# A change to a kernel

A Trainium2 kernel in raw Bass. Each change is traced through the code before it is run; then its result is given, and at the end why.

## The inputs

From the reference program:

~~~python
D_MODEL = 1024
BATCH = 1
SEQ = 512
DEPTH = 1
SB_HEADS = 16
SB_HEAD_DIM = 64
SB_WIDTH = SB_HEADS * SB_HEAD_DIM
RET_HEADS = 4
RET_QK_DIM = 256
RET_V_DIM = 2 * RET_QK_DIM
RET_QK_WIDTH = RET_HEADS * RET_QK_DIM
RET_V_WIDTH = RET_HEADS * RET_V_DIM
N_BRANCH = 2
BLOCK = 128
D_FF = -(-8 * D_MODEL // (3 * 256)) * 256
ROPE_BASE = 10000.0
EPS = 1e-6
N_MOD = 6
IN_SPLITS = (SB_WIDTH, 2 * SB_WIDTH, 3 * SB_WIDTH,
             3 * SB_WIDTH + RET_QK_WIDTH,
             3 * SB_WIDTH + 2 * RET_QK_WIDTH,
             3 * SB_WIDTH + 2 * RET_QK_WIDTH + RET_V_WIDTH,
             3 * SB_WIDTH + 2 * RET_QK_WIDTH + 2 * RET_V_WIDTH)
IN_WIDTH = 3 * SB_WIDTH + 2 * RET_QK_WIDTH + 2 * RET_V_WIDTH + N_BRANCH * D_MODEL
CHUNK = 64
D_MIX = D_MODEL
A_HEADS = 8
A_HEAD_DIM = 64
A_WIDTH = A_HEADS * A_HEAD_DIM
IDX_HEADS = 8
IDX_DIM = 32
TOPK_MAX = 256
B_HEADS = 4
B_KEY_DIM = 64
B_VAL_DIM = 128
B_WIDTH = B_HEADS * B_VAL_DIM
B_KEY_WIDTH = B_HEADS * B_KEY_DIM
def setup_inputs(seed=0):
    out = dict(first_inputs(seed))
    for name, value in second_inputs(seed + 1).items():
        if name != "x":
            out[name + "_2"] = value
    return out
def setup_inputs(seed=0):
    import zlib
    import numpy as np
    out = dict(_drawn_inputs(seed))
    spreads = {}
    factors = {'g_norm1': 2.819,
     'b_branch': 8.0,
     'g_norm2': 2.822,
     'b_gate_2': 8.0,
     'gla_norm_2': 6.794,
     'rel_bias_2': 3.732,
     'norm_ffn_2': 3.945,
     'norm_final_2': 2.834}
    for name, (base, spread) in spreads.items():
        noise = np.random.default_rng([zlib.crc32(name.encode()), seed]).standard_normal(out[name].shape)
        drawn = base * np.exp(spread * noise) if base else spread * noise
        out[name] = jnp.asarray(drawn.astype(out[name].dtype))
    for name, factor in factors.items():
        out[name] = (out[name] * factor).astype(out[name].dtype)
    return out
~~~

## The kernel

This version passes the check below. Parts that the changes do not touch are left out, as marked.

~~~python
import math
from contextlib import ExitStack
import numpy as np
import concourse.bass as bass
from concourse import mybir
F32 = mybir.dt.float32
F32R = mybir.dt.float32r
ALU = mybir.AluOpType
ACTF = mybir.ActivationFunctionType
P = 128
S = 512
D = 1024
# ... lines 13 to 25 left out
WHERE = {(hh, i): (n, off) for n, (_, secs) in enumerate(PATS) for hh, i, off in secs}
# ... lines 27 to 31 left out
ITEMS = [(pr, i) for pr in range(4) for i in range(4)]
# ... lines 33 to 42 left out
def constants():
# ... lines 44 to 52 left out
    lg = np.log(1.0 - 2.0 ** (-5.0 - np.arange(4)))
    dist = np.arange(S)[None, :] - s
    decay = np.stack([np.where(dist >= 0, np.exp(np.maximum(dist, 0) * g), 0.0) / 16.0 for g in lg], 1)
# ... lines 56 to 61 left out
class Plan:
    RINGS = {"G": (0, 1, 2), "Z": (3, 4), "C": (5, 6), "O": (7,)}
# ... lines 64 to 72 left out
    def emit(self, name, *at):
        self.counts[name] = self.counts.get(name, 0) + 1
        self.nth[(name, *at)] = self.counts[name]
        self.order.append((name, *at))
# ... lines 77 to 90 left out
    def give(self, key):
        self.busy.remove(self.bank[key][0])
# ... lines 93 to 116 left out
    def due(self):
        for x in list(self.later):
            if x[0] <= 0:
                self.later.remove(x)
# ... lines 121 to 136 left out
    def job(self, b, half, fn, x=None, lo="pool", by="c", last=None, ada=None, **more):
        self.jobs.append({"b": b, "half": half, "fn": fn, "x": x, "lo": lo, "by": by, "ada": ada,
                          "last": (half == 1) if last is None else last, "x0": 0, "n": KT, "parts": 1,
                          "first": True, "stop": True, "g": [], **more})
    def stage(self, rate=0):
        self.entries += [(n, rate) for n in range(len([e for e in self.entries if e[1] is not None]), len(self.jobs))]
# ... lines 143 to 152 left out
    def prep(self, n):
# ... lines 154 to 159 left out
        if j["ada"] is not None:
# ... lines 161 to 164 left out
    def parts(self, n):
# ... lines 166 to 170 left out
        if j["last"] and "row" not in j:
# ... lines 172 to 185 left out
    def prepare(self, last):
        while self.ahead <= min(last, len(self.jobs) - 1):
            self.prep(self.ahead)
            self.ahead += 1
    def run(self):
        for what, rate in self.entries:
            if rate is None:
# ... lines 193 to 197 left out
            if self.jobs[what]["ada"] is None:
# ... lines 199 to 201 left out
def make_plan():
    p = Plan()
    emit, take, give, do, stage = p.emit, p.take, p.give, p.do, p.stage
    def simple(kind, *at, after=None):
        def fn(n):
            take("G", ("gemm", n, 0), 0)
# ... lines 208 to 218 left out
    def ada_job(a):
        def fn(n):
            for _ in p.jobs[n]["steps"]:
# ... lines 222 to 226 left out
    def ada(a):
        p.job(p.block("w_ada", a * 256), 0, ada_job(a), last=True, ada=a)
# ... lines 229 to 236 left out
    def turn_x1(ks):
        for k in ks:
            take("G", ("xt", k))
# ... lines 240 to 246 left out
    def first_ada(k):
        def fn(n):
# ... lines 249 to 251 left out
            for i, _ in enumerate(p.jobs[n]["steps"]):
# ... lines 253 to 268 left out
    def first_job(k):
        def fn(n):
# ... lines 271 to 275 left out
            p.busy.remove(4)
# ... lines 277 to 289 left out
    for k in range(KT):
        b = p.block(None, 0, src=[("w_ada", 0, k * P, P), ("w_ada", P, D + k * P, P)])
        p.job(b, 0, first_ada(k), last=True, ada=k, loads=1, lead=min(2, 15 - 2 * k))
        p.job(None, 0, first_job(k), x="h1", x0=k, n=1, first=k == 0, stop=k == KT - 1, row=k, lead=min(2, 14 - 2 * k))
    stage()
    def attend(pr):
# ... lines 296 to 303 left out
        def rest(m):
            for _ in range(m):
                yield
# ... lines 307 to 313 left out
        yield from rest(3)
        emit("sba", pr, 1)
        yield from rest(2)
        emit("sba", pr, 2)
        scores(1)
        yield from rest(2)
        emit("sbr", pr, 1)
        yield from rest(2)
# ... lines 322 to 326 left out
        yield from turned(1)
# ... lines 328 to 330 left out
        yield from rest(2)
        yield from turned(2)
# ... lines 333 to 336 left out
        yield from turned(0)
        yield from rest(2)
        emit("sbr", pr, 4)
        yield from rest(2)
        yield from turned(3)
        yield from rest(3)
        yield from turned(4)
        yield from rest(2)
# ... lines 345 to 354 left out
    def v_after(pr):
        def turn():
            take("G", ("sbvt", pr))
            emit("sbvt", pr)
            give(("sbvt", pr))
            p.known.add(("v", pr))
        p.later.append([1, turn])
# ... lines 362 to 377 left out
    def rot_job(what, hh, half):
        def fn(n):
            take("G", ("gemm", n, 0), 0)
# ... lines 381 to 388 left out
    def rv_after(hh, d):
        def turn():
            take("Z", ("rvt", hh, d))
            emit("rvt", hh, d)
            give(("rvt", hh, d))
            p.known.add(("rv", hh, d))
        p.later.append([1, turn])
# ... lines 396 to 400 left out
    def spread(key, n, pause=0):
        emit("sprd", key, n)
        p.of["sprd", key] = p.counts["sprd"]
        for _ in range(pause):
            yield
        emit("sprdm", key)
    def retain(hh):
# ... lines 408 to 423 left out
        yield from spread(("r", hh), 512, pause=6)
# ... lines 425 to 436 left out
    def pret_job(hh, f):
        def fn(n):
            if f == 0:
                p.need(("or", hh))
            for e in range(2):
                take("G", ("gemm", n, e), 0)
# ... lines 443 to 473 left out
    for hh in range(3):
# ... lines 475 to 506 left out
    def out_job(f):
        def fn(n):
# ... lines 509 to 511 left out
            take("G", ("gemm", n, 0), 0)
# ... lines 513 to 523 left out
    def setup2():
        emit("bias_load")
        for _ in range(24):
# ... lines 527 to 533 left out
        for hh in range(8):
            for _ in range(20):
                yield
            emit("bias_copy", hh)
    def norm2():
        p.flush()
        for _ in spread("n2", D):
# ... lines 541 to 553 left out
    def ffn(tag, x, wa, wu, u0, wd, lo, tokens):
        held = []
        def au_job(which, t, key, trio):
            def fn(n):
                if trio is None:
                    take("G", ("gemm", n, 0), 0)
                    p.gemm(n)
                elif trio == 0:
                    for m in range(n, n + 3):
                        take("G", ("gemm", m, 0), 0)
# ... lines 564 to 585 left out
        def down_job(lot, f, x0, first, stop):
            def fn(n):
                key = ("down", lot, f)
                if first:
                    take("G", key, 0)
# ... lines 591 to 624 left out
        for lot, (f0, nf) in enumerate(((0, FA), (FA, FT - FA))):
# ... lines 626 to 643 left out
            else:
                for ch in range(2):
                    for x0 in range(0, nf, 4):
                        kn = min(4, nf - x0)
                        b = p.block(wd, ch * 512, cols=512, k0=f0 + x0, kn=kn)
                        for hf in range(kn // 2):
                            y0 = x0 + 2 * hf
                            p.job(b, hf, tok_job(lot, ch, y0, y0 == 0, y0 + 2 == nf), x=("f" + tag, lot), x0=y0, n=2,
                                  first=y0 == 0, stop=y0 + 2 == nf, by="k", last=hf == kn // 2 - 1, lo=lo)
            stage(0)
    ffn("a", "hn2", "w_ffn_in", "w_ffn_in", FT * P, "w_ffn_out", "dve", False)
    def factors3():
# ... lines 656 to 659 left out
        yield from spread("n3", D, pause=7)
# ... lines 661 to 665 left out
        yield from spread("n3x", D, pause=7)
# ... lines 667 to 676 left out
    def fm(c0, kind, keys, w="w_in_2", after=None, **more):
        b = p.block(w, c0, **more)
        for half, key in enumerate(keys):
            def fn(n, key=key):
                take("G", ("gemm", n, 0), 0)
# ... lines 682 to 689 left out
    def turn_after(name, e):
        def turn():
            take("G", ("tmt", name, e))
            emit("tmt", name, e)
            give(("tmt", name, e))
            p.known.add((name, e))
        p.later.append([1, turn])
    def misc_after(name, e):
        if name == "MI":
            def turn():
                take("Z", "wit")
                emit("wit")
                give("wit")
                p.fore.append(select())
            p.later.append([1, turn])
    def select():
        for i in (1, 2, 3):
            for hh in range(9):
                if hh < 8:
                    if hh % 2 == 0:
                        while p.busy & set(p.RINGS["Z"]):
                            yield
                        for e in range(2):
                            take("Z", ("idx", i, hh + e))
                        emit("idx2", i, hh)
                    emit("idx", i, hh)
                    give(("idx", i, hh))
                if hh:
                    emit("score", i, hh - 1)
                if hh % 2:
                    yield
                    yield
            emit("limit", i)
            for n in range(16):
                emit("best", i, n)
                yield
            emit("chosen", i)
            yield
    fm(1536, "fm", [("QI", 0), ("QI", 1)])
    fm(0, "fm", [("KI", 0), ("MI", 0)], after=misc_after,
       src=[("w_in_2", 32 * r, 1792, 32) for r in range(4)] + [("w_in_2", 128, 2856, 32), ("w_in_2", 160, 1824, 96)])
    stage(1.5)
    fm(1832, "fm", [("GQ", 0), ("GQ", 1)])
    fm(2088, "fm", [("GK", 0), ("GK", 1)])
    for e in range(2):
# ... lines 735 to 757 stand in the diff
            yield
            emit("gg", r)
            yield
            emit("gh", r)
            yield
            emit("gi", r)
            yield
        for r in range(2):
            for cc in range(2):
                take("C", ("kv", r, cc))
                emit("kv", r, cc)
            yield
            emit("st", r)
            give(("kv", r, 0))
            give(("kv", r, 1))
            yield
            for hh in range(2):
                hd = 2 * r + hh
                take("Z", ("gs", hd))
                emit("gs", hd)
                give(("gs", hd))
                yield
                take("C", ("go", hd))
                emit("go", hd)
                yield
                emit("gsq", hd)
                give(("go", hd))
                yield
                take("O", ("g", hd), 2)
                emit("gsum", hd)
                yield from spread(("g", hd), P, pause=5)
                yield
                while ("silu", hd) not in p.known:
# ... lines 791 to 805 stand in the diff
    def silu_after(hd):
        def silu():
            emit("gate_silu", hd)
            p.known.add(("silu", hd))
        p.later.append([1, silu])
    for e in range(2):
        fm(256 * e, "fm", [("QA", 2 * e), ("QA", 2 * e + 1)])
    for e in range(2):
        fm(2872 + 256 * e, "gate", [(2 * e,), (2 * e + 1,)], after=silu_after)
    for e in range(2):
        fm(512 + 256 * e, "fm", [("KA", 2 * e), ("KA", 2 * e + 1)])
    stage(1.1)
    do(p.finish)
    pend = []
    def attn():
        def wanted(n, lag):
            return 0 <= n - lag < len(ITEMS)
        def logits(n):
            pr, i = ITEMS[n]
            if i == 0 and pr + 1 < 4:
                for hh in range(2):
                    emit("bias_row", 2 * pr + 2 + hh)
            for hh in range(2):
                take("Z", ("al", n, hh))
            emit("al", n)
        def turned(n):
            for hh in range(2):
                take("C", ("at", n, hh))
            emit("at", n)
        def values(n):
            pr, i = ITEMS[n]
            if i == 0:
                take("O", ("avo", pr), 0)
            emit("av", n)
            if i == 3:
                emit("avw", pr)
                give(("avo", pr))
                if "h_free" in p.known:
                    p.split("h4", pr, "dve" if pr == 3 else "pool")
# ... lines 845 to 854 stand in the diff
            if wanted(n, 1):
                emit("ae", n - 1)
            yield
            if wanted(n, 2):
                turned(n - 2)
            if n and wanted(n + 1, 0):
                emit("lg", n + 1)
            if wanted(n, 2):
                emit("ac", n - 2)
                for hh in range(2):
                    give(("at", n - 2, hh))
            if wanted(n, 0):
                emit("ag", n)
# ... lines 868 to 873 stand in the diff
                values(n - 3)
            if wanted(n, 1):
                emit("as", n - 1)
            yield
    def split_go(hd):
        p.split("h4", 4 + hd, "dve")
        emit("gos", hd)
    def start_attn():
        p.fore.append(attn())
        for hd in range(4):
            p.later.append([hd, lambda hd=hd: split_go(hd)])
    do(start_attn)
    for e in range(2):
        fm(1024 + 256 * e, "tm", [("VA", 2 * e), ("VA", 2 * e + 1)], after=turn_after)
    stage(0.97)
    def h_free():
        p.known.add("h_free")
        p.mark("h4")
        for pr in pend:
            p.split("h4", pr, "pool")
            emit("qas", pr)
    do(h_free)
    def out2_job(f2, k0):
        def fn(n):
            for e in range(2):
                f = f2 + e
                take("G", ("gemm", n, e), 0)
                p.gemm(n, e)
                if k0 == 0:
                    p.split("h5", f, "dve")
                p.of["out2", k0, f] = n, e
                emit("out2", k0, f, n, e)
                give(("gemm", n, e))
                if k0 == 0:
# ... lines 908 to 918 left out
    def turn_x():
        for _ in range(6):
            yield
        p.flush()
        yield from spread("n4", D, pause=10)
# ... lines 924 to 926 left out
        for k in range(KT):
            for _ in range(8):
# ... lines 929 to 932 left out
    def norm4():
        p.mark("last")
# ... lines 935 to 945 left out
a_sq v_sq pe_sum v_a2 v_n2 v_m1 v_extra v_x3 v_sc v_best a_gb v_gc a_gd v_gd a_ge p_gf a_gg p_gh a_gh p_gi
# ... lines 947 to 951 left out
    def wait_ge(self, name, value):
        if value > self.seen.get(name, 0):
            self.seen[name] = value
            self.eng.wait_ge(self.sems[name], value)
def program(nc, a, out, scratch):
    p = make_plan()
    nth, bank, jobs, of, marks = p.nth, p.bank, p.jobs, p.of, p.marks
    by_no = {j["no"]: j for j in jobs if j["ada"] is None}
# ... lines 960 to 962 left out
    with base:
# ... lines 964 to 968 left out
        TMP = [sb(f"tmp{i}", [P, S]) for i in range(8)]
# ... lines 970 to 989 left out
        vw = [(cell(4), cell(4)) for _ in range(2)]
# ... lines 991 to 1031 left out
        with ExitStack() as ph:
# ... lines 1033 to 1043 left out
            LG = [sb(f"lg{i}", [P, S], ctx=ph) for i in range(5)] + [KI]
# ... lines 1045 to 1049 left out
            with ExitStack() as ph1:
                GQ = sb("GQ", [P, 2, S], ctx=ph1)
                GK = sb("GK", [P, 2, S], ctx=ph1)
# ... lines 1053 to 1064 left out
        V, A_, G, T = nc.vector, nc.scalar, nc.gpsimd, nc.tensor
# ... lines 1066 to 1118 left out
        def fm_of(name, e):
            if name == "KI" or name == "MI":
                return {"KI": KI, "MI": MI}[name][:, :], 1.0
            tile = {"QI": QI, "GQ": GQ, "GK": GK, "QA": QA, "KA": KA}[name]
            return tile[:, e, :], 0.125 if name in ("GQ", "QA") else 1.0
        def in_tokens(tile):
            return tile[:, :].rearrange("p (i c) -> p i c", i=4)
        def free(eng, key):
            b, _, t = bank[key]
# ... lines 1128 to 1130 left out
        def filled(eng, key, more=0):
            b, f, _ = bank[key]
# ... lines 1133 to 1143 left out
        def emptied(eng, key):
            b, _, t = bank[key]
# ... lines 1146 to 1168 left out
        def sync(eng):
# ... lines 1170 to 1194 left out
            def bias_row(hh):
# ... lines 1196 to 1210 left out
            mine = {"setup": setup, "load": load, "row_load": row_load, "bias_load": bias_load, "bias_row": bias_row, "last_row": last_row, "end": end}
# ... lines 1212 to 1214 left out
        def tensor(eng):
# ... lines 1216 to 1238 left out
            def first(n):
                j = jobs[n]
                k = j["x0"]
                _, hi, lo = weights(j)
# ... lines 1243 to 1254 left out
            def job_k(n, part, k):
# ... lines 1256 to 1259 left out
                _, hi, lo = weights(j)
# ... lines 1261 to 1268 left out
                last = k == j["n"] - 1
                t = T.matmul(ps, wl, xh, start=False, stop=j["stop"] and last)
                if last:
                    t.then_inc(s["gemm"], 1)
            def job_tokens(n, lot, ch, kk, i):
# ... lines 1274 to 1278 left out
                _, hi, lo = weights(j)
# ... lines 1280 to 1290 left out
            def turn(key, src):
                zb = free(pe, key)
                for i in range(4):
                    t = T.transpose(zb[:, i * P:(i + 1) * P], src[:, i * P:(i + 1) * P], ident[:, :])
                t.then_inc(fill(key), 1)
            def sbvt(pr):
                emptied(pe, of_job("sbv", pr))
                turn(("sbvt", pr), TMP[4 + pr % 2])
# ... lines 1299 to 1310 left out
            def sbt(pr, n):
                pe.wait_ge("sbr", 2 * nth["sbr", pr, n])
                turn(("sbt", pr, n), ZS[n])
# ... lines 1314 to 1326 left out
            def rvt(hh, d):
                emptied(pe, of_job("rv", hh, d))
                turn(("rvt", hh, d), TMP[2 + d % 2])
# ... lines 1330 to 1375 left out
            def sums(which):
# ... lines 1377 to 1379 left out
                for g, (acc, _) in enumerate(SQS[which]):
                    for i in range(4):
                        T.matmul(ob[:, 4 * g + i:4 * g + i + 1], acc[:, i * P:(i + 1) * P], one, start=g == 0 and i == 0, stop=False, skip_group_check=True)
                pe.wait_ge("a_sq", squared(which, KT - 1))
                for g, (_, tt) in enumerate(SQS[which]):
                    for i in range(4):
                        t = T.matmul(ob[:, 4 * g + i:4 * g + i + 1], tt[:, i * P:(i + 1) * P], one, start=False,
                                     stop=i == 3 and g == len(SQS[which]) - 1, skip_group_check=True)
                t.then_inc(s["pe_sum"], 1)
            def bias():
                zb, cb = free(pe, "bias0"), free(pe, "bias1")
                for n in range(2):
                    pe.wait_ge(f"d_oh{n}", 16)
                T.matmul(zb[0:8, :], few[0:32, :], one_hot[0:32, 0:512], start=True, stop=True).then_inc(fill("bias0"), 1)
                T.matmul(cb[0:8, 0:128], few[0:32, :], one_hot[0:32, 512:640], start=True, stop=True).then_inc(fill("bias1"), 1)
            def wit():
                emptied(pe, of_job("fm", "MI", 0))
                turn("wit", MI)
            def tmt(name, e):
                emptied(pe, of_job("tm", name, e))
                turn(("tmt", name, e), TMP[2 + e % 2])
            def idx2(i, h0):
                w = P * (i + 1)
                emptied(pe, of_job("fm", "QI", 0))
                emptied(pe, of_job("fm", "QI", 1))
                emptied(pe, of_job("fm", "KI", 0))
                zb = [free(pe, ("idx", i, h0 + e)) for e in range(2)]
                for e in range(2):
                    hh, r0 = h0 + e, 32 * ((h0 + e) % 4)
                    T.matmul(zb[e][:, 0:w], QI[r0:r0 + 32, hh // 4, i * P:(i + 1) * P], KI[r0:r0 + 32, 0:w],
                             start=True, stop=True).then_inc(fill(("idx", i, hh)), 1)
            def ga(r):
                pe.wait_ge("d_wu", 16)
                emptied(pe, of_job("fm", "MI", 0))
                zb = free(pe, ("ga", r))
# ... lines 1415 to 1421 stand in the diff
                for e in range(4):
                    emptied(pe, ("tmt", "GV", e))
                cb = free(pe, ("kv", r, cc))
                for parity in range(2):
                    if parity:
                        pe.wait_ge("kv_even", 2 * r + cc + 1)
                    for ch in range(4 * cc + parity, 4 * cc + n, 2):
                        b0 = 64 * parity
                        for hh in range(2):
                            hd = 2 * r + hh
                            t = T.matmul(cb[64 * hh:64 * hh + 64, (ch % 4) * P:(ch % 4 + 1) * P],
                                         KD[b0:b0 + 64, r, ch // 2, 64 * hh:64 * hh + 64],
                                         GV[b0:b0 + 64, ch // 2, hd * P:(hd + 1) * P], start=True, stop=True)
                    t.then_inc(fill(("kv", r, cc)) if parity else s["kv_even"], 1)
            def gs(hd):
                r, lo = hd // 2, 64 * (hd % 2)
                pe.wait_ge("p_gh", r + 1)
                pe.wait_ge("p_gi", r + 1)
                zb = free(pe, ("gs", hd))
                for i in range(4):
                    t = T.matmul(zb[:, i * P:(i + 1) * P], GK[lo:lo + 64, r, i * P:(i + 1) * P],
                                 GQ[lo:lo + 64, r, i * P:(i + 1) * P], start=True, stop=True)
                t.then_inc(fill(("gs", hd)), 1)
            def go(hd):
                r, lo = hd // 2, 64 * (hd % 2)
                emptied(pe, ("gs", hd))
                cb = free(pe, ("go", hd))
                for i in range(4):
                    T.matmul(cb[:, i * P:(i + 1) * P], GV[:, i, hd * P:(hd + 1) * P], TMP[4][:, i * P:(i + 1) * P],
                             start=i == 0, stop=False, skip_group_check=True)
                emptied(pe, ("kv", r, 1))
                for ch in range(1, 8):
                    t = T.matmul(cb[:, ch * 64:(ch + 1) * 64], state(ch - 1)[lo:lo + 64, :], GQ[lo:lo + 64, r, ch * 64:(ch + 1) * 64],
                                 start=False, stop=ch == 7, skip_group_check=True)
# ... lines 1456 to 1485 left out
            def xo(k):
                emptied(pe, of_job("out2", 0, k))
                turn(("xo", k), XR[:, k, :])
            mine = {"setup": setup, "adasum": adasum, "xt": xt, "first": first, "k": job_k, "tk": job_tokens, "sbvt": sbvt, "sbz": sbz, "sbt": sbt,
                    "sbo": sbo, "rvt": rvt, "rs": rs, "rvv": rvv, "rsum": rsum, "gsum": gsum, "sprdm": sprdm, "x2t": x2t,
                    "sums": sums, "bias": bias, "wit": wit, "tmt": tmt, "idx2": idx2, "ga": ga, "gt": gt, "kv": kv, "gs": gs,
# ... lines 1492 to 1501 left out
        def vector(eng):
# ... lines 1503 to 1522 left out
            def ada(n, k):
                b = next(j["b"] for j in jobs if j["ada"] == n)
                view = STG[b % 3][:, :].rearrange("p (k c) -> p k c", k=KT)
                acc, last = ada_sum(n), ada_sum(n)
                if n < 8:
                    acc = BANK[bank["ada_acc"][0]][:, 256 * (n % 2):256 * (n % 2) + 256]
                    if k < KT - 1:
                        last = acc
                if k == 0:
# ... lines 1532 to 1535 left out
                    V.tensor_scalar(last, view[:, 0, :], cact[:, 0:1], None, ALU.mult).then_inc(s["ada"], 1)
                else:
                    ve.wait_ge("ada", 8 * n + k)
                    V.scalar_tensor_tensor(last, view[:, k, :], cact[:, k:k + 1], acc, ALU.mult, ALU.add).then_inc(s["ada"], 1)
# ... lines 1540 to 1566 left out
            def sbr(pr, n):
# ... lines 1568 to 1570 left out
                for _, i, off in PATS[n][1]:
# ... lines 1572 to 1739 left out
            def fm(name, e, n):
                dst, scale = fm_of(name, e)
                gb = product(ve, n)
                emptied(ve, "n3")
                V.scalar_tensor_tensor(dst, gb[:, :], scale, RT[:, :], ALU.mult, ALU.mult).then_inc(empty(("gemm", n, 0)), 1)
            def gate(hd, n):
                gb = product(ve, n)
                V.tensor_tensor(LG[hd][:, :], gb[:, :], RT[:, :], ALU.mult).then_inc(empty(("gemm", n, 0)), 1)
            def wit():
                zv = in_tokens(filled(ve, "wit"))[:, :, 32:40]
                V.tensor_scalar(WI[:, :, :], zv, 8.0 ** -0.5, None, ALU.mult).then_inc(empty("wit"), 1)
            def sw_of(i):
                return SW[:, OFF[i]:OFF[i] + P * (i + 1)]
            def score(i, hh):
                n = nth["score", i, hh]
                sw, tt, wc = sw_of(i), TMP[n % 2][:, 0:P * (i + 1)], WI[:, i, hh:hh + 1]
                emptied(ve, ("idx", i, hh))
                if hh == 0:
                    emptied(ve, "wit")
                    V.tensor_scalar(sw, tt, wc, None, ALU.mult).then_inc(s["v_sc"], 1)
                else:
                    ve.wait_ge("v_sc", n - 1)
                    V.scalar_tensor_tensor(sw, tt, wc, sw, ALU.mult, ALU.add).then_inc(s["v_sc"], 1)
            def limit(i):
                w = P * (i + 1)
                ve.wait_ge("v_sc", 8 * i)
                V.memset(sw_of(i)[0:64, w - 64:w], NEG).then_inc(s["v_best"], 1)
            def best(i, n):
                c = 34 * (i - 1) + 2 * n + 1
                ve.wait_ge("v_best", c)
                V.max(top8, sw_of(i)).then_inc(s["v_best"], 1)
                ve.wait_ge("v_best", c + 1)
                V.match_replace(sw_of(i), top8, sw_of(i), GONE).then_inc(s["v_best"], 1)
            def chosen(i):
# ... lines 1774 to 1787 stand in the diff
                zb = filled(ve, ("gt", r))
                V.tensor_copy(KD[:, r, :, :], in_tokens(zb)).then_inc(empty(("gt", r)), 1)
            def st(r):
                cb = filled(ve, ("kv", r, 0))
# ... lines 1792 to 1797 stand in the diff
                        emptied(ve, ("kv", r, 0))
                        cb = filled(ve, ("kv", r, 1))
                    else:
                        ve.wait_ge("v_st", 5 * r + ch - (ch > 4))
                    t = V.scalar_tensor_tensor(state(ch), state(ch - 1), decs[:, 8 * r + ch:8 * r + ch + 1],
                                               cb[:, ch % 4 * P:(ch % 4 + 1) * P], ALU.mult, ALU.add)
                    t.then_inc(empty(("kv", r, ch // 4)) if ch in (3, 6) else s["v_st"], 1)
            def gs(hd):
                zb = filled(ve, ("gs", hd))
                ve.wait_ge("p_gh", 2)
                if hd:
                    filled(ve, ("go", hd - 1))
                V.tensor_tensor(in_tokens(TMP[4]), in_tokens(zb), matf[:, 1:2, :].to_broadcast([P, 4, P]),
                                ALU.mult).then_inc(empty(("gs", hd)), 1)
            def gn(hd):
                key = ("g", hd)
                rsb = filled(ve, key, 1)
                emptied(ve, ("go", hd))
                V.scalar_tensor_tensor(GO[:, hd, :], TMP[5][:, :], C("gla_norm_2", hd), rsb[:, :], ALU.mult,
                                       ALU.mult).then_inc(empty(key), 1)
            def matn_():
                ve.wait_ge("gemm", marks["two"])
                V.memset(matn[:, :], 0.0).then_inc(s["v_mn"], 1)
                ve.wait_ge("v_mn", 1)
                V.memset(matn[0:64, 64:128], NEG).then_inc(s["v_mn"], 1)
            def ag(n):
                w = P * (ITEMS[n][1] + 1)
                for hh in range(2):
                    m, lg = 2 * n + hh, lg_of(n, hh)
                    zb = filled(ve, ("al", n, hh))
                    ve.wait_ge("p_al", m + 1)
                    V.tensor_tensor_reduce(lg[:, 0:w], zb[:, 0:w], lg[:, 0:w], 1.0, -3e38, ALU.add, ALU.max,
                                           mx[:, m:m + 1]).then_inc(empty(("al", n, hh)), 1)
                    emptied(ve, ("al", n, hh))
                    V.tensor_scalar(nmx[:, m:m + 1], mx[:, m:m + 1], -1.0, None, ALU.mult).then_inc(s["v_ag"], 1)
            def as_(n):
                w = P * (ITEMS[n][1] + 1)
                for hh in range(2):
                    m, lg = 2 * n + hh, lg_of(n, hh)
# ... lines 1837 to 1840 left out
                    V.tensor_scalar(lg[:, 0:w], lg[:, 0:w], r_, None, ALU.mult).then_inc(s["v_as"], 1)
# ... lines 1842 to 1887 left out
            mine = {"setup": setup, "split": split, "ada": ada, "adasum": adasum, "x_norm": x_norm, "mod1": mod1,
# ... lines 1889 to 1891 left out
                    "gate": gate, "wit": wit, "score": score, "limit": limit, "best": best, "chosen": chosen, "gc": gc, "gd": gd,
                    "gt": gt, "st": st, "gs": gs, "gn": gn, "matn": matn_, "ag": ag, "as": as_,
# ... lines 1894 to 1897 left out
        def scalar(eng):
# ... lines 1899 to 1906 left out
            def split(n):
                j = jobs[n]
                src, hi, _ = weights(j)
# ... lines 1910 to 1916 left out
            def x_square():
# ... lines 1918 to 1924 left out
                A_.activation(sd, ss, ACTF.Sqrt, bias=e6, scale=1.0 / D).then_inc(s["a_x"], 1)
# ... lines 1926 to 1928 left out
            def n1(k):
# ... lines 1930 to 1935 left out
                A_.activation(tt[:, :], XR[:, k, :], ACTF.Identity, bias=mod[:, k:k + 1], scale=A1[:, k:k + 1]).then_inc(s["a_n1"], 1)
# ... lines 1937 to 1960 left out
            def sba(pr, n):
# ... lines 1962 to 1968 left out
                A_.activation(tt[:, :], ZS[n][:, :], ACTF.Sigmoid, scale=-1.0).then_inc(s["sba"], 1)
# ... lines 1970 to 2005 left out
            def sprd(key, n):
# ... lines 2007 to 2021 left out
                A_.activation(v, sums_of(key), ACTF.Sqrt, bias=e6, scale=1.0 / n).then_inc(s["a_spread"], 1)
# ... lines 2023 to 2052 left out
            def square(which, f):
# ... lines 2054 to 2056 left out
                for g, (acc, tt) in enumerate(SQS[which]):
                    how = {"scale": C("g_final", f)} if g else {}
# ... lines 2059 to 2076 left out
            def ffn_u(tag, t, n):
                emptied(ac, ("gemm", n, 0))
                ac.wait_ge("gemm", marks["ffn", tag, t // FA])
                high(*fkey(tag, t), TMP[t % 4][:, :])
            def down(lot, f, n):
                if lot:
                    emptied(ac, ("gemm", n, 0))
                    ac.wait_ge("v_set", 3)
                    high("h3", f, XR[:, f, :], scale=GF2[:, f:f + 1])
            def two_load():
                ac.wait_ge("gemm", marks["two"])
                A_.dma_start(wup[:, :], a["w_gate_up_2"][0]).then_inc(s["d_wu"], 16)
                A_.dma_start(reset[:, :], a["k_reset"][:, :]).then_inc(s["d_reset"], 16)
            def tm(name, e, n):
                gb = product(ac, n)
                if e >= 2:
                    filled(ac, ("tmt", name, e - 2))
                elif name == "VA":
                    filled(ac, ("tmt", "GV", e + 2))
                A_.activation(TMP[2 + e % 2][:, :], gb[:, :], ACTF.Copy).then_inc(empty(("gemm", n, 0)), 1)
            def tmt(name, e):
                zb = filled(ac, ("tmt", name, e))
                emptied(ac, "n3")
                dst = (GV if name == "GV" else VA)[:, :, e * P:(e + 1) * P]
                if name == "VA":
                    ac.wait_ge("d_f0", 16)
                    ac.wait_ge("d_f1", 128)
                for i in range(4):
                    t = A_.activation(dst[:, i, :], zb[:, i * P:(i + 1) * P], ACTF.Copy, scale=rt3[:, i:i + 1])
                t.then_inc(empty(("tmt", name, e)), 1)
            def idx(i, hh):
                n, w = nth["idx", i, hh], P * (i + 1)
                zb = filled(ac, ("idx", i, hh))
                if n > 2:
# ... lines 2111 to 2122 stand in the diff
                ac.wait_ge("a_gb", 3 * r + 1)
                A_.activation(e[:, :], e[:, :], ACTF.Exp, scale=-1.0).then_inc(s["a_gb"], 1)
# ... lines 2125 to 2143 stand in the diff
                    emptied(ac, ("g", hd - 1))
                else:
                    ac.wait_ge("p_gi", 2)
                A_.activation(TMP[5][:, :], cb[:, :], ACTF.Copy).then_inc(empty(("go", hd)), 1)
                emptied(ac, ("go", hd))
                A_.activation(tmp8[:, :], TMP[5][:, :], ACTF.Square).then_inc(s["a_gsq"], 1)
            def gate_silu(hd):
                emptied(ac, of_job("gate", hd))
                A_.activation(LG[hd][:, :], LG[hd][:, :], ACTF.Silu).then_inc(s["a_gate"], 1)
            def ae(n):
                for hh in range(2):
                    m, lg = 2 * n + hh, lg_of(n, hh)[:, 0:P * (ITEMS[n][1] + 1)]
                    ac.wait_ge("v_ag", m + 1)
                    A_.activation(lg, lg, ACTF.Exp, bias=nmx[:, m:m + 1], accum_out=rsm[:, m:m + 1]).then_inc(s["a_ae"], 1)
            def copied(n):
                w = P * (ITEMS[n][1] + 1)
                for hh in range(2):
                    cb = filled(ac, ("at", n, hh))
                    if n < 2:
                        ac.wait_ge("v_sc", 24)
                        emptied(ac, ("g", 3))
                        filled(ac, ("go", 3))
                    else:
                        ac.wait_ge("av", n - 1)
                    A_.activation(pt_of(n, hh)[:, 0:w], cb[:, 0:w], ACTF.Copy).then_inc(empty(("at", n, hh)), 1)
            def gos(hd):
                ac.wait_ge("p_gate", hd + 1)
                filled(ac, ("go", 3))
                high("h4", 4 + hd, GO[:, hd, :])
            def qas(pr):
                emptied(ac, ("avo", pr))
                ac.wait_ge("gemm", marks["h4"])
                high("h4", pr, QA[:, pr, :])
            def out2(k0, f, n, e):
                if not k0:
                    emptied(ac, ("gemm", n, e))
                    ac.wait_ge("gemm", marks["two_end"])
                    high("h5", f, XR[:, f, :], scale=C("norm_ffn_2", f))
            def gfb_load():
                ac.wait_ge("gemm", marks["last"])
# ... lines 2184 to 2195 left out
            def last_row(i):
                lo = XT[:, i, 0:S]
                ac.wait_ge("v_end", 3 * i + 1)
                A_.activation(fd[:, i:i + 1], fd[:, i:i + 1], ACTF.Sqrt, bias=e6, scale=1.0 / D).then_inc(s["a_end"], 1)
                ac.wait_ge("v_end", 3 * i + 2)
                ac.wait_ge("v_fin", i + 1)
                A_.activation(lo, lo, ACTF.Copy, scale=fr[:, i:i + 1]).then_inc(s["a_end"], 1)
            mine = {"setup": setup, "split": split, "x_square": x_square, "xt": xt, "n1": n1, "tables": tables,
# ... lines 2204 to 2206 left out
                    "tm": tm, "tmt": tmt, "idx": idx, "gb": gb_, "gd": gd, "ge": ge, "gg": gg, "gh": gh,
# ... lines 2208 to 2212 left out
        def gpsimd(eng):
            po = Engine(eng, s)
            def low(x, k, src):
                hi, lo = operand(x, k)
                high_done(po, x, k)
                G.tensor_tensor(lo, src, hi, ALU.subtract).then_inc(s["x_lo_pool"], 1)
            def split(n):
                j = jobs[n]
                if j["lo"] == "pool":
                    src, hi, lo = weights(j)
                    po.wait_ge("w_hi", j["no"] + 1)
                    G.tensor_tensor(lo, src, hi, ALU.subtract).then_inc(s["w_lo_pool"], 1)
            def n1(k):
                low("h1", k, TMP[k % 4][:, :])
            def masks_():
                filled(po, ("xt", KT - 1))
                G.dma_start(masks[:, :, :], a["k_masks"][:, :, :]).then_inc(s["d_mask"], 16)
            def sbw(pr):
                emptied(po, ("sbo", pr))
                low("os", pr, TMP[6][:, :])
            def ret_load():
                po.wait_ge("gemm", marks["ret"])
                G.dma_start(cosr[:, :, :], a["k_rot"][:, :, :]).then_inc(s["d_rot"], 16)
                G.dma_start(decay[:, :, :], a["k_decay"][:, :, :]).then_inc(s["d_dec"], 16)
            def rot_sum(what, hh, n0, n1_):
                i = of["rot", what, hh]
                dst = (RQ if what == "q" else RK)[hh % 2]
                po.wait_ge("v_rot", 2 * i)
                G.tensor_tensor(dst[:, 0, :], dst[:, 0, :], TMP[0][:, :], ALU.subtract).then_inc(s["p_rot"], 1)
                emptied(po, ("gemm", n0, 0))
                emptied(po, ("gemm", n1_, 0))
                G.tensor_tensor(dst[:, 1, :], dst[:, 1, :], TMP[1][:, :], ALU.add).then_inc(s["p_rot"], 1)
            def rvv(hh, d):
                if d:
                    po.wait_ge("a_rsq", 4 * hh + d + 1)
                    if d > 1:
                        po.wait_ge("p_rsq", 3 * hh + d - 1)
                    G.tensor_tensor(SQ[:, :], SQ[:, :], TMP[7][:, :], ALU.add).then_inc(s["p_rsq"], 1)
            def bias_first():
                emptied(po, "bias0")
                emptied(po, "bias1")
                G.dma_start(scratch[:, 0, :], brow[0:8, :]).then_inc(s["d_f0"], 16)
            def bias_copy(hh):
                po.wait_ge("d_f0", 16)
                src = scratch[hh:hh + 1, 0:1, :].to_broadcast([1, P - 1, 640])
                G.dma_start(scratch[hh:hh + 1, 1:P, :], src).then_inc(s["d_f1"], 16)
            def ffn_a(tag, t, n):
                if tag == "b":
                    tt = TMP[t % 4]
                    po.wait_ge("a_silu", t + 1)
                    G.tensor_tensor(tt[:, :], tt[:, :], RT[:, :], ALU.mult).then_inc(s["p_silu"], 1)
# ... lines 2264 to 2277 stand in the diff
                G.tensor_tensor(GO[:, hd, :], GO[:, hd, :], LG[hd][:, :], ALU.mult).then_inc(s["p_gate"], 1)
            def lg(n):
                pr, i = ITEMS[n]
                w, b0 = P * (i + 1), 384 - P * i
                for hh in range(2):
                    bia = 2 * pr + hh
                    po.wait_ge(f"d_bias{bia % 4}", 16 * (bia // 4 + 1))
                    if n < 2:
                        po.wait_ge("p_gate", 2 * n + hh + 1)
                    if n >= 3:
                        filled(po, ("at", n - 3, hh))
                    if i:
                        po.wait_ge("v_best", 34 * i)
                        chosen = SW[:, OFF[i]:OFF[i] + w]
                    else:
                        po.wait_ge("v_mn", 2)
                        chosen = matn[:, 0:P]
                    G.tensor_tensor(lg_of(n, hh)[:, 0:w], BIA[bia % 4][:, b0:b0 + w], chosen, ALU.add).then_inc(s["p_al"], 1)
            def qas(pr):
                if p.lo["h4", pr][0] == "pool":
                    emptied(po, ("avo", pr))
                    low("h4", pr, QA[:, pr, :])
            mine = {"split": split, "n1": n1, "masks": masks_, "sbw": sbw, "ret_load": ret_load, "rot_sum": rot_sum, "rvv": rvv,
                    "bias_first": bias_first, "bias_copy": bias_copy, "ffn_a": ffn_a, "gf": gf, "gh": gh, "gi": gi, "gn": gn, "lg": lg, "qas": qas}
            for name, *at in p.order:
                if name in mine:
                    mine[name](*at)
        block.sync(sync)
        block.scalar(scalar)
        block.gpsimd(gpsimd)
        block.vector(vector)
        block.tensor(tensor)
_INS = ["x", "w_ada", "w_in", "w_proj_sb", "w_proj_ret", "w_out",
        "w_ffn_in", "w_ffn_out", "w_in_2", "w_gate_up_2", "w_out_2", "rel_bias_2", "w_ffn_gate_2", "w_ffn_up_2", "w_ffn_down_2", "norm_final_2"]
def kernel(**inputs):
    import numpy as _np
    import concourse.bacc as _bacc
    from concourse import mybir as _mybir
    from concourse.bass_utils import run_bass_kernel_spmd as _run
# ... lines 2317 to 2330 left out
~~~

## The check

Each version is built for the chip and then run in the instruction-level simulator with its race detector on. The run must end, and the outputs must be finite and agree with the reference within bounds. A version can fail by a data race, a semaphore race, a deadlock, NaN or inf, wrong values, a read of memory that it has not written, or a refusal by the build. The simulator fills memory that was never written with NaN and refuses most reads of bytes that still belong to an earlier tile.

## Change 1, to the kernel above

~~~diff
--- before.py
+++ after.py
@@ -735,23 +735,36 @@
         fm(2344 + 256 * e, "tm", [("GV", 2 * e), ("GV", 2 * e + 1)], after=turn_after)
     stage(0.65)
     def gla():
+        def rest(m):
+            for _ in range(m):
+                yield
+        for hh in range(2):
+            emit("bias_row", hh)
         emit("tables", "gla")
         for r in range(2):
             take("Z", ("ga", r))
             emit("ga", r)
-            yield
+        yield
+        for r in range(2):
             emit("gb", r)
             give(("ga", r))
-            yield
-            yield
-            emit("gc", r)
-            yield
-            emit("gd", r)
-            yield
-            emit("ge", r)
-            yield
-            emit("gf", r)
-            yield
+            yield from rest(3)
+        emit("gc", 0)
+        yield from rest(3)
+        emit("gd", 0)
+        emit("gc", 1)
+        yield
+        emit("ge", 0)
+        yield
+        emit("gf", 0)
+        yield from rest(2)
+        emit("gd", 1)
+        yield
+        emit("ge", 1)
+        yield
+        emit("gf", 1)
+        yield
+        for r in range(2):
             take("Z", ("gt", r))
             emit("gt", r)
             give(("gt", r))
@@ -791,15 +804,17 @@
                     yield
                 emit("gn", hd)
                 give(("g", hd))
+                if hd % 2:
+                    emit("lg", hd // 2)
                 yield
     def interleave(x, y):
-        live = [x, y]
+        live = [x, y, y]
         while live:
             for g in list(live):
                 try:
                     next(g)
                 except StopIteration:
-                    live.remove(g)
+                    live = [z for z in live if z is not g]
                     continue
                 yield
     do(lambda: p.fore.insert(0, interleave(p.fore.pop(0), gla()) if p.fore else gla()))
@@ -845,10 +860,6 @@
                     emit("qas", pr)
                 else:
                     pend.append(pr)
-        for hh in range(2):
-            emit("bias_row", hh)
-        emit("lg", 0)
-        emit("lg", 1)
         for n in range(len(ITEMS) + 3):
             if wanted(n, 0):
                 logits(n)
@@ -868,6 +879,9 @@
                 for hh in range(2):
                     give(("al", n, hh))
             yield
+            if n < 3:
+                yield
+                yield
             if wanted(n, 3):
                 while ("VA", ITEMS[n - 3][0]) not in p.known:
                     yield
@@ -1415,7 +1429,7 @@
                 T.matmul(zb[:, :], wup[0:16, r * P:(r + 1) * P], MI[0:16, :], start=True, stop=True).then_inc(fill(("ga", r)), 1)
             def gt(r):
                 pe.wait_ge("p_gf", r + 1)
-                turn(("gt", r), TMP[4])
+                turn(("gt", r), TMP[4 + 2 * r])
             def kv(r, cc):
                 n = 4 if cc == 0 else 3
                 emptied(pe, ("gt", r))
@@ -1774,14 +1788,14 @@
                 ve.wait_ge("v_best", 34 * i - 1)
                 V.tensor_scalar(sw_of(i), sw_of(i), -2e38, NEG, ALU.is_gt, ALU.mult).then_inc(s["v_best"], 1)
             def gc(r):
-                y, e = TMP[4], TMP[5]
+                y, e = TMP[4 + 2 * r], TMP[5 + 2 * r]
                 ve.wait_ge("a_gb", 3 * (r + 1))
                 V.scalar_tensor_tensor(y[:, :], y[:, :], 0.0, e[:, :], ALU.max, ALU.add).then_inc(s["v_gc"], 1)
                 ve.wait_ge("d_reset", 16)
                 ve.wait_ge("v_gc", 2 * r + 1)
                 V.tensor_tensor_scan(e[:, :], reset[:, :], y[:, :], 0.0, ALU.mult, ALU.add).then_inc(s["v_gc"], 1)
             def gd(r):
-                yv, ev = (x[:, :].rearrange("p (c t) -> p c t", t=64) for x in TMP[4:6])
+                yv, ev = (x[:, :].rearrange("p (c t) -> p c t", t=64) for x in TMP[4 + 2 * r:6 + 2 * r])
                 ve.wait_ge("v_gc", 2 * r + 2)
                 V.tensor_tensor(yv, ev, ev[:, :, 63:64].to_broadcast([P, 8, 64]), ALU.subtract).then_inc(s["v_gd"], 1)
             def gt(r):
@@ -1792,6 +1806,7 @@
                 if r:
                     filled(ve, ("go", 1))
                 ve.wait_ge("a_gd", r + 1)
+                ve.wait_ge("p_gi", 2)
                 V.tensor_copy(state(0), cb[:, 0:P]).then_inc(s["v_st"], 1)
                 for ch in range(1, 7):
                     if ch == 4:
@@ -2111,12 +2126,9 @@
                     ac.wait_ge("v_sc", n - 2)
                 A_.activation(TMP[n % 2][:, 0:w], zb[:, 0:w], ACTF.Relu, scale=32.0 ** -0.5).then_inc(empty(("idx", i, hh)), 1)
             def gb_(r):
-                y, e = TMP[4], TMP[5]
+                y, e = TMP[4 + 2 * r], TMP[5 + 2 * r]
                 zb = filled(ac, ("ga", r))
                 ac.wait_ge("v_set", 4)
-                if r:
-                    ac.wait_ge("p_gh", r)
-                    ac.wait_ge("p_gi", r)
                 A_.activation(y[:, :], zb[:, :], ACTF.Identity, bias=nbg[:, r:r + 1], scale=-1.0).then_inc(empty(("ga", r)), 1)
                 emptied(ac, ("ga", r))
                 A_.activation(e[:, :], y[:, :], ACTF.Abs).then_inc(s["a_gb"], 1)
@@ -2125,19 +2137,19 @@
                 ac.wait_ge("a_gb", 3 * r + 2)
                 A_.activation(e[:, :], e[:, :], ACTF.Ln, bias=1.0).then_inc(s["a_gb"], 1)
             def gd(r):
-                last = TMP[5][:, :].rearrange("p (c t) -> p c t", t=64)[:, :, 63:64]
+                last = TMP[5 + 2 * r][:, :].rearrange("p (c t) -> p c t", t=64)[:, :, 63:64]
                 ac.wait_ge("v_gc", 2 * r + 2)
                 A_.activation(decs[:, 8 * r:8 * r + 8], last, ACTF.Exp, scale=-1.0 / 16).then_inc(s["a_gd"], 1)
             def ge(r):
                 ac.wait_ge("v_gd", r + 1)
-                A_.activation(TMP[4][:, :], TMP[4][:, :], ACTF.Exp, scale=1.0 / 16).then_inc(s["a_ge"], 1)
+                A_.activation(TMP[4 + 2 * r][:, :], TMP[4 + 2 * r][:, :], ACTF.Exp, scale=1.0 / 16).then_inc(s["a_ge"], 1)
             def gg(r):
                 filled(ac, ("gt", r))
-                A_.activation(TMP[4][:, :], TMP[5][:, :], ACTF.Exp, scale=1.0 / 16).then_inc(s["a_gg"], 1)
+                A_.activation(TMP[4 + 2 * r][:, :], TMP[5 + 2 * r][:, :], ACTF.Exp, scale=1.0 / 16).then_inc(s["a_gg"], 1)
             def gh(r):
                 ac.wait_ge("p_gh", r + 1)
                 ac.wait_ge("a_gg", r + 1)
-                A_.activation(TMP[5][:, :], TMP[5][:, :], ACTF.Exp, scale=-1.0 / 16).then_inc(s["a_gh"], 1)
+                A_.activation(TMP[5 + 2 * r][:, :], TMP[5 + 2 * r][:, :], ACTF.Exp, scale=-1.0 / 16).then_inc(s["a_gh"], 1)
             def gsq(hd):
                 cb = filled(ac, ("go", hd))
                 if hd:
@@ -2264,14 +2276,14 @@
             def gf(r):
                 po.wait_ge("a_ge", r + 1)
                 emptied(po, of_job("fm", "GK", r))
-                G.tensor_tensor(TMP[4][:, :], TMP[4][:, :], GK[:, r, :], ALU.mult).then_inc(s["p_gf"], 1)
+                G.tensor_tensor(TMP[4 + 2 * r][:, :], TMP[4 + 2 * r][:, :], GK[:, r, :], ALU.mult).then_inc(s["p_gf"], 1)
             def gh(r):
                 po.wait_ge("a_gg", r + 1)
-                G.tensor_tensor(GK[:, r, :], GK[:, r, :], TMP[4][:, :], ALU.mult).then_inc(s["p_gh"], 1)
+                G.tensor_tensor(GK[:, r, :], GK[:, r, :], TMP[4 + 2 * r][:, :], ALU.mult).then_inc(s["p_gh"], 1)
             def gi(r):
                 po.wait_ge("a_gh", r + 1)
                 emptied(po, of_job("fm", "GQ", r))
-                G.tensor_tensor(GQ[:, r, :], GQ[:, r, :], TMP[5][:, :], ALU.mult).then_inc(s["p_gi"], 1)
+                G.tensor_tensor(GQ[:, r, :], GQ[:, r, :], TMP[5 + 2 * r][:, :], ALU.mult).then_inc(s["p_gi"], 1)
             def gn(hd):
                 po.wait_ge("a_gate", hd + 1)
                 emptied(po, ("g", hd))
~~~

### Trace

1. The diff by hunk.
- `gla` plan: gains `bias_row` 0 and 1 at its head. Both `ga` now come first, holding both Z banks (3, 4), followed by the r=0/r=1 stages staggered. `gt` to `gi` remain in a loop.
- `gn` plan: after odd hd it emits `lg(hd // 2)`.
- `interleave`: `[x, y, y]`, with removal by identity.
- `attn`: loses the first `bias_row`/`lg` emissions and gains two yields for n<3.
- PE `gt`, vector `gc`/`gd`, ACT `gb`/`gd`/`ge`/`gg`/`gh`, Pool `gf`/`gh`/`gi`: r=1 moves from TMP[4], TMP[5] to TMP[6], TMP[7].
- `st`: gains `p_gi >= 2`. `gb_`: loses `p_gh`/`p_gi` for r=1.

2. Z banks. Does holding both over a yield collide with `select`? `select` tests `while p.busy & set(p.RINGS["Z"]): yield`, takes both, emits idx hh, gives it, runs hh+1 without a yield, gives it, and only then yields. So it never suspends holding Z. `gla` takes ga 0 and ga 1, yields, gives ga 0 after `gb` 0 and ga 1 three yields later. If `select` comes to its busy test meanwhile, it idles there and resumes. `gla` waits on nothing from `select` there. `wit` also takes Z, but `select` is appended only after `give("wit")`. Closed.

3. `interleave`. When y ends, the copied list may still hold the second y. `next` raises StopIteration again, the filter changes nothing, and `continue` follows. If x ends first, `[y, y]` remains. The same generator is never entered re-entrantly. Closed.

4. Counter order. Vector order is gc0, gd0, gc1, gd1, so v_gc runs 1,2 then 3,4. gd(0) waits `2 * r + 2` = 2, and gc(1)'s scan waits 3. ACT order is gb0 (a_gb 1..3), gb1 (4..6), gd0, ge0, gd1, ge1. gc(0) waits 3, gc(1) waits 6, and gb1's inner waits are 4 and 5. v_gd, a_gd, a_ge and p_gf each count in r order. Every awaited producer is emitted before its consumer: ge0 after gd0, gf0 after ge0, gd1 after gc1, gt0 after gf0. There is no cycle among them.

5. TMP[4], TMP[5] for r=0. y and e are written by ACT and combined by vector after a_gb 3. The vector `gd` overwrites y after v_gc 2, so the scan has read it. ACT `ge` waits v_gd 1, Pool `gf` waits a_ge 1, PE `gt` waits p_gf 1. ACT `gg` overwrites TMP[4] only after `filled(ac, ("gt", r))`. Pool `gh` waits a_gg 1, ACT `gh` overwrites TMP[5] after a_gg 1, and Pool `gi` waits a_gh 1. The slice `TMP[4 + 2 * r:6 + 2 * r]` at r=1 is TMP[6:8], two tiles, as the unpacking needs.

6. Removed waits. Formerly gb1 overwrote TMP[4]/TMP[5], so it needed Pool gh0 and gi0 finished. It now writes TMP[6]/TMP[7], which those do not read. Does a later writer of TMP[4] lose an implied order? Vector `gs` waits p_gh 2, which covers gh0. For hd=0 the copy into TMP[5] waits p_gi 2, covering gi0. Later heads use `filled(... ("go", hd - 1))` for TMP[4] and `emptied(ac, ("g", hd - 1))` for TMP[5]. Closed.

7. Earlier users of TMP[6]/TMP[7]. `sbw` reads TMP[6] and `rvv` reads TMP[7], both on Pool in the first layer, far before; their results feed the projections that the second layer consumes. The `SQS` tiles are left out. If they are these tiles, PE `sums` reads them before PE `ga`, and gb1 waits on the fill of ga 1. The PSUM page of the Trainium skill says matmuls start and complete in program order, so those reads are done. Other second-layer users in left-out lines cannot be settled.

8. Later users. `state(k)` is left out, but seven 128-column states fit TMP[6] and TMP[7], and the added wait suggests that alias. Is p_gi 2 enough? gi(1) waits a_gh 2, the last ACT write of TMP[7]. ACT gh(1) itself waits `p_gh` 2, Pool's last read of TMP[6], and a_gg 2, which follows the fill of gt 1, PE's read of TMP[6]. Therefore st(0) cannot touch either tile before all r=1 readers end. gi(1) is emitted before every `kv` and `st`, so the wait is satisfiable. The state write for r=1 retains `filled(ve, ("go", 1))`.

9. `kv` reads GV after `emptied(pe, ("tmt", "GV", e))`. Could faster `gla` place kv before the last GV turn in PE order, hanging PE? The first kv comes after 17 `gla` yields plus the gt/gg/gh/gi yields of both r, 25 or so. At two in three interleaved steps it is over 30 steps from the start. The last `tmt` sits in `p.later` with a count of 1, and `do` follows `stage(0.65)`. `due` is partly left out, yet the margin is large.

10. `lg` moved. lg(0) is emitted after gn(1), lg(1) after gn(3).
- Tiles: `lg_of` is unseen. The waits `2 * n + hh + 1` match LG[0], LG[1] for n=0 (p_gate 1, 2) and LG[2], LG[3] for n=1 (p_gate 3, 4). Pool's own gn is the only remaining reader of each gate tile, and its increment is awaited.
- lg(1), with i=1, waits v_best 34: limit 1, best 32, chosen 1 make 34. `select` reaches chosen 1 after 24 yields plus Z waits, while `gla` needs roughly 90 to reach hd=3, even at double pace. Even a late emission would leave Pool waiting on vector.
- p_al keeps the order lg0, lg1, then lg2 at n=1 in `attn`. No duplicate remains, since the guard `if n and wanted(n + 1, 0)` skips lg(1).
- lg(0) needs v_mn 2. Apart from its own `v_mn` 1, `matn_` waits only `marks["two"]`, the same mark as `two_load`, whose wup feeds `ga`. Its emission is in left-out lines.

11. `bias_row` 0 and 1 now precede the KA weight loads on the sync queue. Could their wait need something those loads feed? Then it would hang. The body of `bias_row` and the placement of BIA are left out. The printed consumer waits `d_bias` 16 for first uses. `bias_copy` rows are emitted by `setup2`, started well before the second layer's jobs. Nothing printed ties BIA to a tile live in `gla`. This stays open but unsupported.

12. `attn` start. `copied` for n<2 waits v_sc 24, g 3 emptied and go 3 filled. go 3 follows p_gi 2, so TMP[6]/TMP[7] as possible `pt_of` tiles are free too, their states having been read by go. The two extra yields for n<3 come after `give(("al", n, hh))`; the C pair was given as well. `do(p.finish)` precedes `start_attn`, which keeps gos after gn.

13. Weighing. No fault follows from the printed lines. The riskiest new access is gb1's and `st`'s sharing of TMP[6]/TMP[7], closed by `ve.wait_ge("p_gi", 2)` through the a_gh, p_gh and a_gg chain. The remaining risk is a hidden wait in `bias_row` or a hidden alias of BIA, which would show as a hang or a race. The forecast is that the version passes.

Verdict before the run: it passes the check (chance of passing: 79 in 100).

### Result

The version passed the check. It also gave the right result on a Trainium2 chip.

## Why change 1 passed

A near version failed with a data race:

~~~text
RaceCondition: Single-core race (core 0)
WRITE(tmp7) without proper synchronization with prior op READ(tmp7) which is Pool instruction #208, but this WRITE is only synchronized with Pool instructions through #207.
Prior Instruction I-3022 :  PL TensorTensor wait:S[s_taken1]>=72 out=[dt.float32@GQ_set+512:[[1024, 128], [1, 512]]] in=[dt.float32@GQ_set+512:[[1024, 128], [1, 512]], dt.float32@tmp7_set:[[512, 128], [1, 512]]] op=AluOpType.mult  update:S[s_p_gi]++1
[cut]
~~~

From that version to this one:

~~~diff
--- before.py
+++ after.py
@@ -1807,4 +1807,5 @@
                     filled(ve, ("go", 1))
                 ve.wait_ge("a_gd", r + 1)
+                ve.wait_ge("p_gi", 2)
                 V.tensor_copy(state(0), cb[:, 0:P]).then_inc(s["v_st"], 1)
                 for ch in range(1, 7):
~~~

The change moves the r=1 gate work to TMP[6] and TMP[7], and the near version's message shows that a write into tmp7 can meet Pool's read there. I-3022 multiplies `GQ_set+512` by tmp7 and updates `s_p_gi`, which is `gi(1)`. The two versions differ only by `ve.wait_ge("p_gi", 2)` in `st`, so the unordered write is a state write, likely in `st(0)` (the message cuts the writer's id, and `state` is left out).

Without the line, `st(0)` has its `kv` fill and `a_gd` 1, and neither covers `gi(1)`. The message says that order reached Pool #207 but not #208. With the line, `gi(1)` must finish first. It waits a_gh 2; `gh(1)` on ACT waits p_gh 2 and a_gg 2, and `gg(1)` waits the `gt` 1 fill. The one wait therefore covers the last Pool, ACT and PE uses of both tiles. `gi(1)` is emitted before every `st`, so the wait adds no cycle.

In the kernel before the change, r=1 used TMP[4] and TMP[5], so `gi` never read tmp7. The removed `gb_` waits guarded reuse of those two tiles, which r=1 no longer makes.

The deciding rule comes from the message: a write on one engine needs a wait that covers another engine's earlier read. The Trainium skill's overview agrees that engines are ordered only through semaphores. The near version on a chip: not run.

The trace in hindsight. The forecast was right. Step 8 decided it: it inferred the state alias, named the added wait and followed it through a_gh, p_gh, a_gg and the `gt` fill.

Step 10 is false in "roughly 90 to reach hd=3". The printed yields are 17 + 8 = 25 to the first `kv`, then 2 + 10 + 10 + 2 + 10 + 9 = 43, so 68 up to `gn(3)`, plus any wait for silu. Its conclusion stands, because Pool waits for v_best 34.

Steps 7, 11 and 12 rested on left-out lines (`SQS`, `bias_row`, BIA, `pt_of`), and step 9 on the partly left-out `due`. The pass settles these for the simulator; the chip run gave the right result.

To carry over. When a stage's second pass moves to other scratch tiles, find the next writer of those tiles and check that it waits for the last reader on every engine, since waits that guarded the old tiles do not cover the new ones.
